# A change to a kernel

A Trainium2 kernel in raw Bass. Each change is traced through the code before it is run; then its result is given, and at the end why.

## The inputs

From the reference program:

~~~python
D_MODEL = 1024
BATCH = 1
SEQ = 256
DEPTH = 1
GRID_W = 64
CTX_LEN = 256
EPS = 1e-6
ROPE_THETA = 10000.0
Q_BLOCK = 128
DIFF_HEADS = 4
DIFF_HEAD_DIM = 64
DIFF_V_DIM = 2 * DIFF_HEAD_DIM
DIFF_WIDTH = DIFF_HEADS * DIFF_V_DIM
DIFF_SCALE = DIFF_HEAD_DIM ** -0.5
MLA_HEADS = 4
MLA_NOPE = 128
MLA_ROPE = 64
MLA_V = 128
MLA_Q_RANK = 256
MLA_KV_RANK = 128
MLA_WIDTH = MLA_HEADS * MLA_V
MLA_SCALE = (MLA_NOPE + MLA_ROPE) ** -0.5
MIX_WIDTH = DIFF_WIDTH + MLA_WIDTH
ROPE_PAIRS = DIFF_HEAD_DIM // 4
IN_SPLITS = (DIFF_HEADS * 2 * DIFF_HEAD_DIM,
             DIFF_HEADS * 2 * DIFF_HEAD_DIM,
             DIFF_HEADS * DIFF_V_DIM,
             MLA_Q_RANK,
             MLA_KV_RANK,
             MLA_ROPE)
IN_COLS = sum(IN_SPLITS)
N_EXPERTS = 32
TOP_K = 4
D_FF = 1024
SWIGLU_LIMIT = 7.0
SWIGLU_ALPHA = 1.702
MOE_BLOCK = 128
POOL_WINDOWS = (2, 4, 8, 16)
POOL_GROUP = D_MODEL // 8
POOL_WIDTH = len(POOL_WINDOWS) * POOL_GROUP
DIL_HEADS_PER_GROUP = 4
S5_CH = 16
def setup_inputs(seed=0):
    out = dict(first_inputs(seed))
    for name, value in second_inputs(seed + 1).items():
        if name != "x":
            out[name + "_2"] = value
    return out
def setup_inputs(seed=0):
    import zlib
    import numpy as np
    out = dict(_drawn_inputs(seed))
    spreads = {}
    factors = {'attn_norm_w': 3.099,
     'q_norm_w': 8.0,
     'kv_norm_w': 8.0,
     'lambda_q1': 3.338,
     'lambda_q2': 200.0,
     'lambda_k2': 3.135,
     'subln_w': 3.532,
     'router_b': 10.663,
     'b1': 8.0,
     'b2': 8.0,
     'attn_norm_g_2': 4.152,
     'pool_scale_2': 6.681,
     's5_a_re_2': 64.0,
     's5_a_im_2': 31.4,
     's5_log_dt_2': 33.096,
     's5_b_re_2': 43.752,
     's5_b_im_2': 44.896,
     's5_c_re_2': 44.16,
     's5_c_im_2': 43.416,
     'ffn_norm_g_2': 13.331,
     'final_norm_g_2': 22.829,
     'rel_bias_2': 3.505}
    for name, (base, spread) in spreads.items():
        noise = np.random.default_rng([zlib.crc32(name.encode()), seed]).standard_normal(out[name].shape)
        drawn = base * np.exp(spread * noise) if base else spread * noise
        out[name] = jnp.asarray(drawn.astype(out[name].dtype))
    for name, factor in factors.items():
        out[name] = (out[name] * factor).astype(out[name].dtype)
    return out
~~~

## The kernel

This version passes the check below. Parts that the changes do not touch are left out, as marked.

~~~python
from contextlib import ExitStack
import concourse.bass as bass
from concourse import mybir
ALU = mybir.AluOpType
ACT = mybir.ActivationFunctionType
F32 = mybir.dt.float32
AX_X = mybir.AxisListType.X
EPS = 1e-6
NS = 8
NX = 5
SLOT = 2048
NE = 32
S = 128
BIG = 1.0e30
PAR = {}
CST = {}
# ... lines 17 to 25 left out
CST_N = _table(CST, [("ident", 128), ("ones", 128), ("rot", 128), ("tri", 128), ("before", 128), ("iota", 2 * S), ("cos", 256), ("sin", 256),
                     ("m01", 384), ("mneg", 384), ("inv", 1024), ("eps", 1)])
class Waits:
    def __init__(self, eng):
        self.eng, self.seen = eng, {}
    def wait_ge(self, sem, value):
        if value > self.seen.get(id(sem), 0):
            self.eng.wait_ge(sem, value)
            self.seen[id(sem)] = value
class Order:
    def __init__(self, waits, sem):
        self.waits, self.sem, self.n = waits, sem, 0
    def count(self, ins):
        ins.then_inc(self.sem, 1)
        self.n += 1
        return self.n
    def wait(self):
        self.waits.wait_ge(self.sem, self.n)
class Group:
    def __init__(self, bank, n, room, use):
        self.bank, self.n, self.room, self.use = bank, n, room, use
class Load:
    def __init__(self, slot, fill, after, src, m, n, rank=None):
        self.slot, self.fill, self.after, self.src, self.m, self.n, self.rank = slot, fill, after, src, m, n, rank
class Plan:
    def __init__(self, slots):
        self.n, self.uses, self.groups, self.parts, self.ticks, self.ups = 0, [0] * 8, {}, {}, {}, {}
        self.slots, self.turn, self.fills, self.spent_at = list(slots), 0, {}, {}
        self.loads, self.weights, self.open = [], {}, {}
# ... lines 55 to 59 left out
    def group(self, key, bank=None, moved=True, parts=1):
        bank = self.next_bank() if bank is None else bank
        self.n += parts
        room = self.uses[bank]
        self.uses[bank] += 1 if moved else 0
        self.groups[key] = Group(bank, self.n, room, self.uses[bank])
        return bank
# ... lines 67 to 78 left out
    def weight(self, key, src, n, per=4):
        k = src.shape[0] // 128
        self.weights[key] = (per, [self.load(src[a * 128:(a + min(per, k - a)) * 128, :], min(per, k - a), n) for a in range(0, k, per)])
    def expert(self, key, src, m, n, rank):
        self.weights[key] = (m, [self.load(src, m, n, rank)])
    def spent(self, key):
        for one in self.weights[key][1]:
            self.spent_at[one.slot] = self.n
def build(nc, I, out):
    ctx = ExitStack()
    with ctx:
        def sb(name, n):
            return ctx.enter_context(nc.sbuf_tensor(name, [128, n], F32))
        def sem(name):
            return ctx.enter_context(nc.semaphore(name))
        ring = sb("ring", NS * SLOT)
        par = sb("par", PAR_N)
        cst = sb("cst", CST_N)
        xT = sb("xT", 2048)
        small = sb("small", 480)
        most = ctx.enter_context(nc.sbuf_tensor("most", [128, 2], mybir.dt.int32))
# ... lines 100 to 103 left out
        PS = ctx.enter_context(nc.psum_tensor("PS", [128, 4096], F32))
# ... lines 105 to 109 left out
        def Pm(name, i=None):
            a, b = PAR[name]
            return par[:, a:b] if i is None else par[:, a + i:a + i + 1]
        at = [0, 0]
        def take(*dims):
            n = 1
            for d in dims:
                n *= d
            a = at[0]
            at[0] += n
            assert at[0] <= AR, at[0]
            v = arena[:, a:a + n]
            if len(dims) == 2:
                v = v.rearrange("p (a b) -> p a b", a=dims[0])
            return v
        def sm(n=1):
            a = at[1]
            at[1] += n
            assert at[1] <= 480
            return small[:, a:a + n]
# ... lines 130 to 135 left out
        eps = cst[:, CST["eps"][0]:CST["eps"][1]]
        ones = C("ones")
        ident = C("ident")
        xv = xT[:, :].rearrange("p (k t) -> p k t", k=8)
        pe_done = sem("pe_done")
        moved = [sem(f"bank_moved{i}") for i in range(8)]
        slot_in = [sem(f"slot_in{i}") for i in range(NS + NX)]
# ... lines 143 to 150 left out
        wr_in, rbrow_in, wrs_ready, x1_square, root_early = sem("wr_in"), sem("rbrow_in"), sem("wrs_ready"), sem("x1_square"), sem("root_early")
        sub_square, sub_diag, b1_zero = sem("sub_square"), sem("sub_diag"), sem("b1_zero")
        b1col = Pm("b1").rearrange("p (e j) -> p e j", e=NE)
        plan = Plan(range(NS))
        plan.rotate(range(8))
        G, T, RMS = plan.groups, plan.ticks, {}
        def psum(key, a=0, b=512):
            g = G[key].bank * 512
            return PS[:, g + a:g + b]
        def rms_plan(key, K, n, bank=None):
# ... lines 161 to 183 left out
        mods = sm(96).rearrange("p (j v) -> p j v", v=2)
# ... lines 185 to 226 left out
        side = [one for m in (1, 2) for one in [("mrow", m, k) for k in range(8)] + [("mcol", m)]]
        sums = {}
# ... lines 229 to 352 left out
            def tile(key, k, a, b):
                per, mine = plan.weights[key]
                one = mine[k // per]
                w.wait_ge(slot_in[one.slot], 16 * one.fill)
                v = slot_view(one.slot)[:, 0:one.m * one.n].rearrange("p (k n) -> p k n", k=one.m)
                return v[:, k % per, a:b]
            def room(g):
                w.wait_ge(moved[g.bank], g.room)
# ... lines 361 to 791 left out
        yacc = take(8, 256)
# ... lines 793 to 812 left out
        route_root, route_dve, route_act, gT_ready = sem("route_root"), sem("route_dve"), sem("route_act"), sem("gT_ready")
# ... lines 814 to 819 stand in the diff
                plan.group(("hm", t, c))
        base = plan.turn % NS
        plan.slots = [NS + i for i in range(NX)] + plan.slots[base:] + plan.slots[:base]
        plan.turn = 0
# ... lines 824 to 827 left out
            plan.group(("pos", t))
# ... lines 829 to 865 stand in the diff
            for i in range(8):
                yield [("phase", i)]
            for k in range(7):
                yield [("power", k)]
# ... lines 870 to 882 stand in the diff
                fixed = x.first and i == 0
                if kind == "pick":
                    p.tick("pick", i)
                elif kind == "gather":
# ... lines 887 to 928 left out
                elif kind == "softmax":
                    p.group(("posT",))
                    p.group(("gT",))
                elif kind == "permute":
                    p.group(("permute",))
# ... lines 934 to 950 stand in the diff
            def room(g):
                w.wait_ge(moved[g.bank], g.room)
# ... lines 953 to 963 left out
# ... lines 964 to 970 stand in the diff
                return PS[:, o + a:o + b]
            def room(g):
                w.wait_ge(x.moved[g.bank], g.room)
            def arrived(key):
# ... lines 975 to 981 stand in the diff
# ... lines 982 to 992 left out
                elif kind == "gates":
                    i = s[1]
                    r0, lanes, first, width = x.units[i]
# ... lines 996 to 1002 left out
                elif kind == "up":
                    _, i, k = s
                    r0, lanes, first, width = x.units[i]
# ... lines 1006 to 1023 left out
                elif kind == "down":
                    i = s[1]
                    r0, lanes, first, width = x.units[i]
# ... lines 1027 to 1101 left out
                elif kind == "bias":
# ... lines 1103 to 1107 left out
                    pe.matmul(bank(s, 0, 384), tabr[0:33, h:h + 1].to_broadcast([33, 128]), hot[0:33, h // 4 * 384:(h // 4 + 1) * 384], start=True, stop=True, skip_group_check=True).then_inc(x.pe_done, 1)
        def scalar_route(act, w):
            g = G["route",]
            w.wait_ge(pe_done, g.n)
            act.activation(r2, psum(("route",), 64, 66), ACT.Sqrt, scale=1.0 / 1024, bias=eps).then_inc(route_root, 1)
            act.dma_start(b2s[0:32, :], I["b2"]).then_inc(b2_in, 16)
# ... lines 1114 to 1116 left out
            for t in range(2):
                for c in range(2):
# ... lines 1119 to 1131 stand in the diff
                    for c in range(2):
# ... lines 1133 to 1142 left out
                elif kind == "up" and s[2] == 7:
                    i = s[1]
                    for c in range(2):
# ... lines 1146 to 1148 left out
                        act.activation(sg[c], gm[c], ACT.Sigmoid, scale=1.702).then_inc(x.gate_sig, 1)
                elif kind == "down":
# ... lines 1151 to 1153 left out
                    act.activation(ysr[:, 512:1024], bank(("down", i, 1)), ACT.Copy).then_inc(x.moved[g.bank], 1)
                elif kind == "flip":
                    i = s[1]
                    for c in range(2):
                        g = g_of["flip", i, c]
                        w.wait_ge(x.pe_done, g.n)
                        act.activation(actT[:, c * 4:c * 4 + 4, :], bank(("flip", i, c)).rearrange("p (a b) -> p a b", a=4), ACT.Copy).then_inc(x.moved[g.bank], 1)
                elif kind == "b2":
                    for c in range(4):
# ... lines 1163 to 1168 stand in the diff
                    w.wait_ge(x.pe_done, g.n)
                    w.wait_ge(skew_out[h % 2], 16 * (h // 2))
                    act.activation(tb[h % 2], bank(s, 0, 384), ACT.Copy).then_inc(x.moved[g.bank], 1)
                    w.wait_ge(x.moved[g.bank], g.use)
                    act.dma_start(skew[h, :, :], tb[h % 2]).then_inc(skew_out[h % 2], 16)
                elif kind == "phase":
                    if s[1] == 0:
                        act.activation(dt, Pm("s5_ldt"), ACT.Exp).then_inc(ph_act, 1)
# ... lines 1177 to 1186 left out
        def vector_route(dve, w, own):
# ... lines 1188 to 1203 left out
            last = [0, 0]
# ... lines 1205 to 1239 left out
            for t in range(2):
                g = G["pos", t]
                w.wait_ge(pe_done, g.n)
# ... lines 1243 to 1256 stand in the diff
                    r0, lanes, first, width = x.units[i]
                    at_of = posm if x.first and i == 0 else posS
                    if i:
                        w.wait_ge(x.pe_done, g_of["gates", i - 1].n)
# ... lines 1261 to 1269 left out
                elif kind == "gates":
                    i = s[1]
                    r0, lanes, first, width = x.units[i]
# ... lines 1273 to 1285 left out
                elif kind == "up" and s[2] == 7:
                    i = s[1]
                    w.wait_ge(x.pe_done, g_of["up", i, 3].n)
                    for c in range(2):
                        if i:
                            w.wait_ge(x.gate_sig, 2 * i - 1 + c)
# ... lines 1292 to 1297 left out
                    for c in range(2):
                        w.wait_ge(x.gate_sig, 2 * i + c + 1)
                        dve.tensor_tensor(um[c], um[c], sg[c], ALU.mult).then_inc(x.acted, 1)
                elif kind == "down":
                    i = s[1]
# ... lines 1303 to 1308 stand in the diff
                        g = g_of["y", i, c]
                        if i:
                            w.wait_ge(x.moved[g_of["y", i - 1, c].bank], g_of["y", i - 1, c].use)
                        elif x.first:
                            w.wait_ge(moved[g_of["b2", c].bank], g_of["b2", c].use)
                        w.wait_ge(x.pe_done, g.n)
                        dve.tensor_tensor(yacc[:, 2 * c:2 * c + 2, :], bank(("y", i, c)).rearrange("p (a b) -> p a b", a=2), yacc[:, 2 * c:2 * c + 2, :], ALU.add).then_inc(x.moved[g.bank], 1)
# ... lines 1316 to 1319 left out
                    own.count(dve.scalar_tensor_tensor(out=krow[0:32, :], in0=bank(("count",), 0, 32)[0:32, :], scalar=32.0, in1=keyrow[0:32, :], op0=ALU.mult, op1=ALU.add))
                    own.count(dve.tensor_scalar(kcol[0:32, :], bank(("count",), 32, 33)[0:32, :], 32.0, keycol[0:32, :], ALU.mult, ALU.add))
                    dve.tensor_copy(ccol[0:32, :], bank(("count",), 32, 33)[0:32, :]).then_inc(moved[g.bank], 1)
# ... lines 1323 to 1360 left out
                    own.count(dve.tensor_copy(posS, bank(("permute",), 0, 64).rearrange("p (a b) -> p a b", a=2)))
                    dve.tensor_copy(gS, bank(("permute",), 64, 128).rearrange("p (a b) -> p a b", a=2)).then_inc(moved[g.bank], 1)
# ... lines 1363 to 1453 left out
        def load_all(sp, w, loads, done, filled):
            known = {}
            for one in loads:
                v = slot_view(one.slot)[:, 0:one.m * one.n].rearrange("p (k n) -> p k n", k=one.m)
                if one.rank is None:
                    w.wait_ge(done, one.after)
                    sp.dma_start(v, one.src.rearrange("(k p) n -> p k n", p=128)).then_inc(filled[one.slot], 16)
                else:
                    if one.rank not in known:
                        w.wait_ge(ids_ready, 1)
                        known[one.rank] = sp.value_load(ids[0:1, one.rank:one.rank + 1], min_val=0, max_val=NE - 1)
                    w.wait_ge(done, one.after)
                    sp.dma_start(v, one.src[bass.ds(known[one.rank], 1), :, :].rearrange("e (k p) n -> p (e k) n", p=128)).then_inc(filled[one.slot], 16)
# ... lines 1467 to 1480 stand in the diff
        dlq, dlk, dlv = take(6, 256), take(6, 256), take(2, 768)
# ... lines 1482 to 1487 left out
        wide = [take(768) for _ in range(2)]
        turned = [take(768) for _ in range(2)]
        mgf = take(2048)
        mg = mgf.rearrange("p (k t) -> p k t", k=8)
# ... lines 1492 to 1498 left out
        dmx, dden = [sm() for _ in range(8)], [sm() for _ in range(8)]
# ... lines 1500 to 1502 left out
        hn = take(8, 256)
# ... lines 1504 to 1510 stand in the diff
        dil_max, dil_exp, dil_p = sem("dil_max"), sem("dil_exp"), sem("dil_p")
# ... lines 1512 to 1516 left out
        POST = []
        def projT_steps(name, c0, tiles):
            for j in range(0, tiles, 2):
                yield [("projT", name, c0, tiles, j)]
# ... lines 1521 to 1527 left out
        def filler_steps():
# ... lines 1529 to 1532 left out
            first = [("poolmix",)]
            for one in gate_steps(2):
                yield first + one
                first = []
            first = [("poolprod",)]
            for f in range(8):
                yield first + [("branch", 0, f)]
                first = []
            yield from gate_steps(1)
        def attention_steps():
# ... lines 1543 to 1546 left out
            first = [("bias_of", 0)]
            for hs in range(4):
                if hs < 3:
                    first.append(("bias_of", hs + 1))
                for i in range(3):
                    for t in range(2):
                        yield first + [("dil", hs, t, i)]
                        first = []
        def recurrence_steps():
            yield [("s5init",)]
            left = []
            for q in range(4):
                for hp in range(2):
                    yield left + [("s5body", q, hp)]
                    left = [("s5out", q, hp)]
                left.append(("s5y", q))
# ... lines 1563 to 1570 stand in the diff
            POST += one
        put(rec)
        for one in projV_steps("sv", 3840, 512):
            POST += one
        for n, one in enumerate(filler_steps()):
# ... lines 1576 to 1581 left out
        for one in rec:
            POST += one
        POST.append(("gelu",))
        for one in att:
# ... lines 1586 to 1590 left out
        POST += [("x2", f) for f in range(8)]
# ... lines 1592 to 1594 left out
        turn_of = {k: -1 for k in ROTS}
# ... lines 1596 to 1603 stand in the diff
            RMS[key] = (q, 8, 256)
# ... lines 1605 to 1615 stand in the diff
                    plan.weight((name, j // 4), w2i[:, c0 + j * 128:c0 + (j + m) * 128], m * 128)
                plan.group(s, from_rot("f"))
                plan.groups[name, j] = plan.groups[name, j + 1] = G[s]
                if j % 4 == 2 or j + 2 >= tiles:
                    plan.spent((name, j // 4))
# ... lines 1621 to 1701 left out
        plan.slots = [6, 7] + plan.slots[base:] + plan.slots[:base]
        plan.turn = 0
# ... lines 1704 to 1719 left out
        for c in range(11):
            plan.weight(("wd", c), I["w_down"][c * 256:(c + 1) * 256, :], 1024, per=2)
            plan.n += 1
# ... lines 1723 to 1728 stand in the diff
        turned_of = {}
        for s in POST:
# ... lines 1731 to 1739 left out
        def tensor_post(pe, w):
            def tile(key, k, a, b):
                per, mine = plan.weights[key]
                one = mine[k // per]
                w.wait_ge(slot_in[one.slot], 16 * one.fill)
                v = slot_view(one.slot)[:, 0:one.m * one.n].rearrange("p (k n) -> p k n", k=one.m)
# ... lines 1746 to 1773 stand in the diff
                    _, name, c0, n, j, t = s
# ... lines 1775 to 1912 left out
                elif kind == "x2":
                    f = s[1]
                    w.wait_ge(mg_ready, plan.ups["mg"])
                    room(G[s])
                    for k in range(8):
# ... lines 1918 to 1924 stand in the diff
# ... lines 1925 to 1932 left out
            for c in range(11):
# ... lines 1934 to 1938 left out
# ... lines 1939 to 1945 stand in the diff
                    if k >= 2:
                        w.wait_ge(sq_spent, q + k - 1)
                    act.activation(tiles[k % 2][:, 0:256], xv[:, k, :], ACT.Square).then_inc(sq_ready, 1)
                w.wait_ge(sq_spent, q + 8)
                act.activation(to, psum(("rms", key), 0, 256), ACT.Sqrt, scale=1.0 / 1024, bias=eps).then_inc(moved[g.bank], 1)
            for i in range(2):
# ... lines 1952 to 1966 stand in the diff
                elif kind == "projV":
# ... lines 1968 to 1970 left out
                    act.activation(proj_dest(name)[:, t, j:j + m], psum(s, 0, m), ACT.Copy).then_inc(moved[g.bank], 1)
# ... lines 1972 to 2034 left out
            for f in range(22):
# ... lines 2036 to 2039 left out
# ... lines 2040 to 2055 stand in the diff
                own.count(dve.reciprocal(r, r))
                own.wait()
# ... lines 2058 to 2070 stand in the diff
                    w.wait_ge(gate_s, n)
                    if bi == 0:
                        dve.tensor_tensor(mg[:, f, :], psum(s, 256, 512), sg, ALU.mult).then_inc(moved[g.bank], 1)
# ... lines 2074 to 2237 left out
            for i in range(4):
                g = G["acc", i]
                dve.tensor_tensor(xv[:, 2 * i:2 * i + 2, :], psum(("acc", i)).rearrange("p (a b) -> p a b", a=2), xv[:, 2 * i:2 * i + 2, :], ALU.add).then_inc(moved[g.bank], 1)
            for i in range(4):
# ... lines 2242 to 2249 stand in the diff
                if s[0] == "s5init":
# ... lines 2251 to 2272 left out
                        pool.dma_start(Tr[hs % 2][:, a, :], rows.rearrange("(p n) -> p n", n=383)[:, 0:256]).then_inc(T_in[hs % 2], 16)
# ... lines 2274 to 2280 stand in the diff
                    for i in range(4):
# ... lines 2282 to 2297 left out
        def tensor(pe):
# ... lines 2299 to 2313 stand in the diff
            w = Waits(dve)
# ... lines 2315 to 2329 stand in the diff
            w = Waits(act)
# ... lines 2331 to 2343 stand in the diff
            w = Waits(pool)
# ... lines 2345 to 2368 stand in the diff
        "router_w": (1024, 32), "router_b": (1, 32), "w1": (32, 1024, 2048), "w2": (32, 1024, 1024), "b2": (32, 1024),
# ... lines 2370 to 2374 left out
def constants():
# ... lines 2376 to 2378 left out
    def put(name, a):
        lo, hi = CST[name]
# ... lines 2381 to 2421 left out
def kernel(**inputs):
# ... lines 2423 to 2429 left out
    def put(name, a):
        lo, hi = PAR[name]
# ... lines 2432 to 2441 left out
    cst, hot = constants()
# ... lines 2443 to 2463 left out
~~~

## The check

Each version is built for the chip and then run in the instruction-level simulator with its race detector on. The run must end, and the outputs must be finite and agree with the reference within bounds. A version can fail by a data race, a semaphore race, a deadlock, NaN or inf, wrong values, a read of memory that it has not written, or a refusal by the build. The simulator fills memory that was never written with NaN and refuses most reads of bytes that still belong to an earlier tile.

## Change 1, to the kernel above

~~~diff
--- before.py
+++ after.py
@@ -814,6 +814,7 @@
         most_ready = sem("most_ready")
         skew_out, tabs_out = [sem(f"skew_out{i}") for i in range(2)], [sem(f"tabs_out{i}") for i in range(4)]
         tabr_one, ph_act, ph_dve, pw_ready = sem("tabr_one"), sem("phase_act"), sem("phase_dve"), sem("powers_ready")
+        fin_attn, fin_sq, fin_r, fin_u = sm(8), sm(16).rearrange("p (k v) -> p k v", v=2), sm(4), sm(2)
         plan.rotate(range(4))
         for t in range(2):
             for c in range(2):
@@ -829,37 +830,41 @@
         MAIN_UNITS = [(0, 1, 0, 128), (16, 4, 0, 32), (4, 2, 0, 64), (6, 2, 0, 64), (1, 1, 0, 128), (20, 4, 0, 32), (8, 2, 0, 64),
                       (2, 1, 0, 128), (24, 4, 0, 32), (10, 2, 0, 64), (12, 2, 0, 64), (3, 1, 0, 128), (28, 4, 0, 32), (14, 2, 0, 64)]
         MORE_UNITS = [(r, 1, 128 if r < 4 else 64, 128) for r in range(16)] + [(4, 2, 192, 64)] + [(r, 4, 32, 32) for r in range(16, 32, 4)]
-        def expert_steps(units, side, sort):
-            last = len(units) - 1
-            yield ("pick", 0)
-            if sort[8]:
+        def expert_steps(lo, hi, side, sort):
+            last = hi - 1
+            yield ("pick", lo)
+            if lo == 0 and sort[8]:
                 yield ("count",)
-            yield ("gather", 0)
-            if sort[8]:
+            yield ("gather", lo)
+            if lo == 0 and sort[8]:
                 yield ("ids",)
-            for i in range(last + 1):
+            for i in range(lo, hi):
                 for k in range(8):
                     yield ("up", i, k)
-                    if i == 0:
+                    if i == lo:
                         yield from sort[k]
+                        if k == 2:
+                            yield ("gates", lo)
+                            yield ("pick", lo + 1)
                     elif k in (2, 4, 6):
                         yield from next(side, [])
-                if i:
+                if i > lo:
                     yield ("down", i - 1)
                 if i < last:
                     yield ("gather", i + 1)
                     yield ("gates", i + 1)
-                if i:
+                if i > lo:
                     yield ("scatter", i - 1)
                 elif sort[8]:
                     yield ("b2",)
                 yield ("flip", i)
                 if i + 2 <= last:
                     yield ("pick", i + 2)
+            if hi == len(MAIN_UNITS):
+                yield from [s for one in side for s in one]
+                yield ("early",)
             yield ("down", last)
             yield ("scatter", last)
-            for one in side:
-                yield from one
         def side_steps():
             for h in range(12):
                 yield [("bias", h)]
@@ -870,13 +875,13 @@
             for q in range(4):
                 yield [("table0", q)]
                 yield [("table", q)]
-        SORT = {k: [] for k in range(9)}
-        SORT[0], SORT[1], SORT[2], SORT[8] = [("softmax",)], [("permute",)], [("gates", 0), ("pick", 1)], [("b2",)]
         PLAIN = {k: [] for k in range(9)}
-        PLAIN[0] = [("gates", 0), ("pick", 1)]
-        def plan_experts(x, p):
+        SORT = dict(PLAIN)
+        SORT[0], SORT[1], SORT[8] = [("softmax",)], [("permute",)], [("b2",)]
+        CUT, LAST = 7, len(MAIN_UNITS) - 1
+        def plan_experts(x, p, steps):
             p.rotate(range(4, 8))
-            for s in x.steps:
+            for s in steps:
                 kind = s[0]
                 i = s[1] if len(s) > 1 else 0
                 r0, lanes, first, width = x.units[i] if kind not in ("bias", "phase", "power", "table", "table0") else (0, 0, 0, 0)
@@ -934,17 +939,23 @@
                 elif kind == "bias":
                     p.group(s)
         class Experts:
-            def __init__(self, units, of_plan, side, sort, first, tag):
+            def __init__(self, units, of_plan, first, tag):
                 self.units, self.plan, self.first = units, of_plan, first
-                self.steps = list(expert_steps(units, iter(side), sort))
-                plan_experts(self, of_plan)
                 self.picked, self.spread = sem("picked" + tag), sem("spread" + tag)
                 self.gate_sig, self.acted = sem("gate_sig" + tag), sem("acted" + tag)
-        EXPERTS = Experts(MAIN_UNITS, plan, side_steps(), SORT, True, "")
-        MAIN_N, MAIN_USES, MAIN_LOADS = plan.n, list(plan.uses), len(plan.loads)
+        EXPERTS = Experts(MAIN_UNITS, plan, True, "")
+        SIDE = side_steps()
+        HEAD_STEPS = list(expert_steps(0, CUT, SIDE, SORT))
+        plan_experts(EXPERTS, plan, HEAD_STEPS)
+        HEAD_N, HEAD_USES, HEAD_LOADS = plan.n, list(plan.uses), len(plan.loads)
+        TAIL_STEPS = list(expert_steps(CUT, len(MAIN_UNITS), SIDE, PLAIN))
+        plan_experts(EXPERTS, plan, TAIL_STEPS)
+        MAIN_N, MAIN_USES = plan.n, list(plan.uses)
         dve_own_more = sem("dve_own_more")
         more = Plan(plan.slots)
-        MORE = Experts(MORE_UNITS, more, [], PLAIN, False, "_more")
+        MORE = Experts(MORE_UNITS, more, False, "_more")
+        MORE_STEPS = list(expert_steps(0, len(MORE_UNITS), iter([]), PLAIN))
+        plan_experts(MORE, more, MORE_STEPS)
         MORE.pe_done, MORE.moved, MORE.slot_in = sem("pe_done_more"), [sem(f"bank_moved_more{i}") for i in range(8)], [sem(f"slot_in_more{i}") for i in range(NS + NX)]
         EXPERTS.pe_done, EXPERTS.moved, EXPERTS.slot_in = pe_done, moved, slot_in
         def tensor_route(pe, w):
@@ -964,7 +975,7 @@
             room(G["pos", 1])
             pe.matmul(psum(("pos", 1), 0, 32), ones, rps[0][:, 0:32], start=True, stop=False, skip_group_check=True)
             pe.matmul(psum(("pos", 1), 0, 32), C("before"), rps[1][:, 0:32], start=False, stop=True, skip_group_check=True).then_inc(pe_done, 1)
-        def tensor_experts(pe, w, x):
+        def tensor_experts(pe, w, x, steps):
             g_of = x.plan.groups
             def bank(key, a=0, b=512):
                 o = g_of[key].bank * 512
@@ -975,7 +986,7 @@
                 one = x.plan.weights[key][1][0]
                 w.wait_ge(x.slot_in[one.slot], 16 * one.fill)
                 return slot_view(one.slot)
-            for s in x.steps:
+            for s in steps:
                 kind = s[0]
                 if kind == "gather":
                     i = s[1]
@@ -1119,13 +1130,13 @@
                     g = G["hm", t, c]
                     w.wait_ge(pe_done, g.n)
                     act.activation(hm[t][:, c * 512:(c + 1) * 512], psum(("hm", t, c)), ACT.Copy, scale=r2[:, t:t + 1]).then_inc(moved[g.bank], 1)
-        def scalar_experts(act, w, own, x):
+        def scalar_experts(act, w, own, x, steps):
             g_of = x.plan.groups
             def bank(key, a=0, b=512):
                 o = g_of[key].bank * 512
                 return PS[:, o + a:o + b]
             dt, th, kk, wc, wsn, lbr, lbi, dn, t1, t2, t3, t4, t5 = phase_t
-            for s in x.steps:
+            for s in steps:
                 kind = s[0]
                 if kind == "gather":
                     i = s[1]
@@ -1163,6 +1174,9 @@
                         g = g_of["b2", c]
                         w.wait_ge(pe_done, g.n)
                         act.activation(yacc[:, 2 * c:2 * c + 2, :], bank(("b2", c)).rearrange("p (a b) -> p a b", a=2), ACT.Copy).then_inc(moved[g.bank], 1)
+                elif kind == "early":
+                    w.wait_ge(x.gate_sig, 2 * LAST + 2)
+                    act.activation(fin_r, eps.to_broadcast([128, 4]), ACT.Sqrt).then_inc(root_early, 1)
                 elif kind == "bias":
                     h = s[1]
                     g = g_of[s]
@@ -1243,14 +1257,14 @@
                 dve.scalar_tensor_tensor(out=posm[:, t, :], in0=psum(("pos", t), 0, 32), scalar=1.0, in1=rps[t][:, 0:32], op0=ALU.add, op1=ALU.mult).then_inc(moved[g.bank], 1)
             for t in range(2):
                 w.wait_ge(moved[G["pos", t].bank], G["pos", t].use)
-        def vector_experts(dve, w, own, x):
+        def vector_experts(dve, w, own, x, steps):
             g_of = x.plan.groups
             def bank(key, a=0, b=512):
                 o = g_of[key].bank * 512
                 return PS[:, o + a:o + b]
             dt, th, kk, wc, wsn, lbr, lbi, dn, t1, t2, t3, t4, t5 = phase_t
             are, aim = Pm("s5_are"), Pm("s5_aim")
-            for s in x.steps:
+            for s in steps:
                 kind = s[0]
                 if kind == "pick":
                     i = s[1]
@@ -1303,6 +1317,24 @@
                     g = g_of["down", i, 0]
                     w.wait_ge(x.pe_done, g_of["down", i, 1].n)
                     dve.tensor_copy(ysr[:, 0:512], bank(("down", i, 0))).then_inc(x.moved[g.bank], 1)
+                elif kind == "early":
+                    for c in range(4):
+                        one = g_of["y", LAST - 1, c]
+                        w.wait_ge(x.moved[one.bank], one.use)
+                    for j in range(8):
+                        own.count(dve.scalar_tensor_tensor(out=xv[:, j, :], in0=yacc[:, j, :], scalar=mods[:, 40 + j, 0:1], in1=xv[:, j, :], op0=ALU.mult, op1=ALU.add))
+                    own.count(dve.tensor_tensor(fin_attn, Pm("fin_w"), Pm("attn2_w"), ALU.mult))
+                    own.count(dve.memset(fin_sq[:, :, 0:1], 1.0))
+                    own.count(dve.tensor_tensor(fin_sq[:, :, 1], Pm("fin_w"), Pm("fin_w"), ALU.mult))
+                elif kind == "scatter" and x.first and s[1] == LAST:
+                    own.wait()
+                    for c in range(4):
+                        g = g_of["y", LAST, c]
+                        w.wait_ge(x.pe_done, g.n)
+                        for q in range(2):
+                            j = 2 * c + q
+                            m = dve.scalar_tensor_tensor(out=xv[:, j, :], in0=bank(("y", LAST, c), q * 256, (q + 1) * 256), scalar=mods[:, 40 + j, 0:1], in1=xv[:, j, :], op0=ALU.mult, op1=ALU.add)
+                        m.then_inc(x.moved[g.bank], 1)
                 elif kind == "scatter":
                     i = s[1]
                     for c in range(4):
@@ -1467,14 +1499,17 @@
         def all_done(w, x):
             w.wait_ge(x.pe_done, x.plan.n)
         def first_done(w):
+            w.wait_ge(pe_done, HEAD_N)
+            for b in range(8):
+                w.wait_ge(moved[b], HEAD_USES[b])
+        def experts_done(w):
             w.wait_ge(pe_done, MAIN_N)
             for b in range(8):
                 w.wait_ge(moved[b], MAIN_USES[b])
         plan.slots, plan.turn = list(range(6)), 0
         at[0] = 0
-        fence_t = sm(4)
-        sqp = [take(256) for _ in range(2)]
-        rf2 = take(256)
+        rows2 = take(2, 256)
+        fin_d = [take(128) for _ in range(4)]
         xn = take(8, 256)
         us = take(4, 256)
         sbq, sbk, sbv = take(4, 256), take(4, 256), take(2, 512)
@@ -1504,7 +1539,7 @@
         hh = take(22, 256)
         gsf = [take(256) for _ in range(3)]
         w2i = I["w_in_2"]
-        fence_sem, xm_ready = sem("fences"), sem("xm_ready")
+        fin_ready, fin_square, fin_root = sem("fin_ready"), sem("fin_square"), sem("fin_root")
         norm_done = sem("norm_done")
         bt_in, ct_in, tab_in, T_in = sem("bt_in"), sem("ct_in"), sem("tab_in"), [sem(f"T_in{i}") for i in range(2)]
         stick_z, stick_s, stick_e, stick_w = sem("stick_z"), sem("stick_s"), sem("stick_e"), sem("stick_w")
@@ -1563,8 +1598,7 @@
             yield left
         def put(it):
             POST.extend(next(it, []))
-        for one in projT_steps("us", 4352, 4):
-            POST += one
+        POST += [("us", 0), ("us", 1), ("norm",), ("us", 2), ("spread",), ("us", 3)]
         rec, att = recurrence_steps(), attention_steps()
         put(rec)
         for one in list(projT_steps("sq", 2816, 4)) + list(projT_steps("sk", 3328, 4)):
@@ -1596,8 +1630,6 @@
         def from_rot(name):
             turn_of[name] += 1
             return ROTS[name][turn_of[name] % len(ROTS[name])]
-        plan.group("fence", 4, moved=False)
-        FENCE = plan.n
         def norm_plan(key):
             q = plan.ups["sq"]
             plan.ups["sq"] = q + 8
@@ -1605,11 +1637,20 @@
             plan.group(("rms", key), plan.next_bank(), parts=0)
             plan.tick("rb", key)
         plan.rotate(range(8))
-        norm_plan("fin")
-        norm_plan("attn2")
         for s in POST:
             kind = s[0]
-            if kind == "projT":
+            if kind == "us":
+                if s[1] == 0:
+                    plan.weight("w_us", w2i[:, 4352:4864], 512)
+                plan.group(s, (0, 1, 5, 6)[s[1]])
+                if s[1] == 3:
+                    plan.spent("w_us")
+            elif kind == "norm":
+                plan.group(s, from_rot("a"))
+            elif kind == "spread":
+                plan.group(("factor",), from_rot("a"))
+                plan.group(s, from_rot("a"))
+            elif kind == "projT":
                 _, name, c0, tiles, j = s
                 if j % 4 == 0:
                     m = min(4, tiles - j)
@@ -1723,6 +1764,8 @@
             plan.groups["wd", c] = plan.n
             plan.spent(("wd", c))
         norm_plan("fin2")
+        xw = mg
+        sqx = [(wide + turned)[k // 3][:, k % 3 * 256:k % 3 * 256 + 256] for k in range(8)]
         wide_of, kinds = {}, [s for s in POST if s[0] in ("stick", "dil") and s[-1] == 0]
         for i, s in enumerate(kinds):
             wide_of[s[:-1]] = i
@@ -1746,28 +1789,52 @@
                 return v[:, k % per, a:b]
             def room(g):
                 w.wait_ge(moved[g.bank], g.room)
+            def normed(k):
+                one = G["factor",]
+                if k < 7:
+                    w.wait_ge(norm_done, k + 1)
+                else:
+                    w.wait_ge(moved[one.bank], one.use)
             def norm_sums(key, tiles):
                 q = RMS[key][0]
                 room(G["rms", key])
                 for k in range(8):
                     w.wait_ge(sq_ready, q + k + 1)
                     pe.matmul(psum(("rms", key), 0, 256), ones, tiles[k % 2][:, 0:256], start=k == 0, stop=k == 7, skip_group_check=True).then_inc(sq_spent, 1)
-            w.wait_ge(fence_sem, 3)
-            for b in range(8):
-                w.wait_ge(moved[b], MAIN_USES[b])
-            pe.matmul(PS[:, 4 * 512:4 * 512 + 1], ones, cst[:, 0:1], start=True, stop=True, skip_group_check=True).then_inc(pe_done, 1)
-            w.wait_ge(xm_ready, 1)
-            norm_sums("fin", sqp)
-            norm_sums("attn2", sqp)
-            w.wait_ge(norm_done, 2)
             for s in POST:
                 kind = s[0]
-                if kind == "projT":
+                if kind == "us":
+                    a = s[1] * 128
+                    room(G[s])
+                    for k in range(8):
+                        w.wait_ge(fin_ready, k + 1)
+                        i = pe.matmul(psum(s, 0, 256), tile("w_us", k, a, a + 128), xw[:, k, :], start=k == 0, stop=k == 7, skip_group_check=True)
+                    i.then_inc(pe_done, 1)
+                elif kind == "norm":
+                    room(G[s])
+                    for t in range(2):
+                        for k in range(8):
+                            w.wait_ge(fin_square, k + 1)
+                            i = pe.matmul(psum(s, 2 * t, 2 * t + 2), sqx[k][:, t * 128:(t + 1) * 128], fin_sq[:, k, :], start=k == 0, stop=k == 7, skip_group_check=True)
+                    i.then_inc(pe_done, 1)
+                elif kind == "spread":
+                    w.wait_ge(fin_root, 4)
+                    room(G["factor",])
+                    for n in range(2):
+                        i = pe.matmul(psum(("factor",), n * 128, (n + 1) * 128), ones, fin_d[n], start=True, stop=True, skip_group_check=True)
+                    i.then_inc(pe_done, 1)
+                    w.wait_ge(fin_root, 6)
+                    room(G[s])
+                    for n in range(4):
+                        i = pe.matmul(psum(s, n * 128, (n + 1) * 128), ones, fin_d[n], start=True, stop=True, skip_group_check=True)
+                    i.then_inc(pe_done, 1)
+                elif kind == "projT":
                     _, name, c0, tiles, j = s
                     room(G[s])
                     for q in range(2):
                         a = (j + q) % 4 * 128
                         for k in range(8):
+                            normed(k)
                             i = pe.matmul(psum(s, q * 256, (q + 1) * 256), tile((name, j // 4), k, a, a + 128), xn[:, k, :], start=k == 0, stop=k == 7, skip_group_check=True)
                     i.then_inc(pe_done, 1)
                 elif kind == "projV":
@@ -1918,7 +1985,7 @@
                         i = pe.matmul(psum(s, 0, 256), tile(("w_out2", f // 4), k, f % 4 * 128, f % 4 * 128 + 128), mg[:, k, :], start=k == 0, stop=k == 7, skip_group_check=True)
                     i.then_inc(pe_done, 1)
             norm_sums("ffn2", sqf)
-            w.wait_ge(norm_done, 3)
+            w.wait_ge(norm_done, 8)
             for f in range(22):
                 s = ("ff", f)
                 room(G[s])
@@ -1939,7 +2006,6 @@
                 i.then_inc(pe_done, 1)
             norm_sums("fin2", sqf)
         def scalar_post(act, w, own):
-            act.activation(fence_t[:, 1:2], eps, ACT.Copy).then_inc(fence_sem, 1)
             def norm_squares(key, tiles, to):
                 q, g = RMS[key][0], G["rms", key]
                 for k in range(8):
@@ -1952,15 +2018,24 @@
                 w.wait_ge(skew_out[i], 96)
             for q in range(4):
                 w.wait_ge(tabs_out[q], 32)
-            w.wait_ge(pe_done, FENCE)
-            w.wait_ge(xm_ready, 1)
-            norm_squares("fin", sqp, rf2)
-            w.wait_ge(norm_done, 1)
-            norm_squares("attn2", sqp, rf2)
+            w.wait_ge(pe_done, MAIN_N)
+            for k in range(8):
+                one = EXPERTS.plan.groups["y", LAST, k // 2]
+                w.wait_ge(moved[one.bank], one.use)
+                act.activation(xw[:, k, :], xv[:, k, :], ACT.Copy, scale=fin_attn[:, k:k + 1]).then_inc(fin_ready, 1)
+            for k in range(8):
+                act.activation(sqx[k], xv[:, k, :], ACT.Square).then_inc(fin_square, 1)
             for s in POST:
                 kind = s[0]
                 g = G.get(s)
-                if kind == "projT":
+                if kind == "norm":
+                    w.wait_ge(fin_root, 1)
+                    w.wait_ge(moved[g.bank], g.use)
+                    act.activation(fin_r, fin_r, ACT.Sqrt).then_inc(fin_root, 1)
+                elif kind == "spread":
+                    w.wait_ge(pe_done, g.n)
+                    act.activation(rows2, psum(s).rearrange("p (a b) -> p a b", a=2), ACT.Copy).then_inc(moved[g.bank], 1)
+                elif kind == "projT":
                     _, name, c0, tiles, j = s
                     w.wait_ge(pe_done, g.n)
                     act.activation(proj_dest(name)[:, j:j + 2, :], psum(s).rearrange("p (a b) -> p a b", a=2), ACT.Copy).then_inc(moved[g.bank], 1)
@@ -2040,16 +2115,10 @@
                 act.activation(gsf[f % 3], psum(("ff", f), 0, 256), ACT.Sigmoid).then_inc(ff_s, 1)
             for i in range(4):
                 w.wait_ge(moved[G["acc", i].bank], G["acc", i].use)
-            w.wait_ge(norm_done, 3)
+            w.wait_ge(norm_done, 8)
             norm_squares("fin2", sqf, rff)
         def vector_post(dve, w, own):
             merged = Order(w, mg_ready)
-            dve.memset(fence_t[:, 0:1], 0.0).then_inc(fence_sem, 1)
-            w.wait_ge(pe_done, FENCE)
-            for j in range(8):
-                i = dve.scalar_tensor_tensor(out=xv[:, j, :], in0=yacc[:, j, :], scalar=mods[:, 40 + j, 0:1], in1=xv[:, j, :], op0=ALU.mult, op1=ALU.add)
-            i.then_inc(xm_ready, 1)
-            w.wait_ge(xm_ready, 1)
             def norm_apply(key, to, wname, r):
                 g = G["rms", key]
                 w.wait_ge(moved[g.bank], g.use)
@@ -2058,13 +2127,44 @@
                 for k in range(8):
                     i = dve.scalar_tensor_tensor(out=to[:, k, :], in0=xv[:, k, :], scalar=Pm(wname, k), in1=r, op0=ALU.mult, op1=ALU.mult)
                 i.then_inc(norm_done, 1)
-            norm_apply("fin", xv, "fin_w", rf2)
-            w.wait_ge(norm_done, 1)
-            norm_apply("attn2", xn, "attn2_w", rf2)
             for s in POST:
                 kind = s[0]
                 g = G.get(s)
-                if kind == "branch":
+                if kind == "norm":
+                    sums = psum(s, 0, 4).rearrange("p (t v) -> p t v", v=2)
+                    w.wait_ge(pe_done, g.n)
+                    w.wait_ge(root_early, 2)
+                    own.count(dve.tensor_scalar(fin_u, sums[:, :, 0], EPS / 1024, EPS * EPS, ALU.mult, ALU.add))
+                    dve.tensor_scalar(fin_r[:, 2:4], sums[:, :, 0], 1.0 / 1024, EPS, ALU.mult, ALU.add).then_inc(fin_root, 1)
+                    own.wait()
+                    dve.scalar_tensor_tensor(out=fin_r[:, 0:2], in0=sums[:, :, 1], scalar=1.0 / 1024, in1=fin_u, op0=ALU.mult, op1=ALU.add).then_inc(moved[g.bank], 1)
+                    w.wait_ge(fin_root, 2)
+                    own.count(dve.reciprocal(fin_r, fin_r))
+                    own.wait()
+                    for n in range(4):
+                        dve.tensor_scalar(fin_d[n], ident, fin_r[:, n:n + 1], None, ALU.mult).then_inc(fin_root, 1)
+                elif kind == "spread":
+                    experts_done(w)
+                    one = G["factor",]
+                    w.wait_ge(pe_done, one.n)
+                    for k in range(8):
+                        i = dve.scalar_tensor_tensor(out=xn[:, k, :], in0=xv[:, k, :], scalar=fin_attn[:, k:k + 1], in1=psum(("factor",), 0, 256), op0=ALU.mult, op1=ALU.mult)
+                        if k < 7:
+                            i.then_inc(norm_done, 1)
+                        else:
+                            i.then_inc(moved[one.bank], 1)
+                    w.wait_ge(moved[one.bank], one.use)
+                    w.wait_ge(moved[g.bank], g.use)
+                    for q in range(3):
+                        one = G["us", q]
+                        w.wait_ge(pe_done, one.n)
+                        dve.tensor_tensor(us[:, q, :], psum(("us", q), 0, 256), rows2[:, 0, :], ALU.mult).then_inc(moved[one.bank], 1)
+                    for k in range(8):
+                        own.count(dve.scalar_tensor_tensor(out=xv[:, k, :], in0=xv[:, k, :], scalar=Pm("fin_w", k), in1=rows2[:, 1, :], op0=ALU.mult, op1=ALU.mult))
+                elif kind == "us" and s[1] == 3:
+                    w.wait_ge(pe_done, g.n)
+                    dve.tensor_tensor(us[:, 3, :], psum(s, 0, 256), rows2[:, 0, :], ALU.mult).then_inc(moved[g.bank], 1)
+                elif kind == "branch":
                     _, bi, f = s
                     n = T["branch", s[1:]]
                     sg = gs[(n - 1) % 3]
@@ -2242,8 +2342,7 @@
                 w.wait_ge(moved[G["acc", i].bank], G["acc", i].use)
             norm_apply("fin2", xv, "fin2_w", rff)
         def pool_post(pool, w, own):
-            pool.memset(fence_t[:, 2:3], 0.0).then_inc(fence_sem, 1)
-            w.wait_ge(pe_done, FENCE)
+            experts_done(w)
             for i in range(2):
                 w.wait_ge(skew_out[i], 96)
             for s in POST:
@@ -2274,7 +2373,8 @@
                 elif s[0] == "poolmix":
                     pa, pb = mgf[:, 0:1024].rearrange("p (a b) -> p a b", a=4), mgf[:, 1024:2048].rearrange("p (a b) -> p a b", a=4)
                     inv = C("inv").rearrange("p (a b) -> p a b", a=4)
-                    w.wait_ge(norm_done, 2)
+                    for q in range(4):
+                        w.wait_ge(pe_done, G["us", q].n)
                     for j in range(4):
                         w.wait_ge(moved[G["pu", j].bank], G["pu", j].use)
                     src = pu
@@ -2299,15 +2399,16 @@
             w = Waits(pe)
             tensor_pre(pe, w)
             tensor_route(pe, w)
-            tensor_experts(pe, w, EXPERTS)
+            tensor_experts(pe, w, EXPERTS, HEAD_STEPS)
             w.wait_ge(most_ready, 1)
             with pe.If(pe.value_load(most[0:1, 0:1], min_val=0, max_val=512) > S):
                 inside = Waits(pe)
                 first_done(inside)
-                tensor_experts(pe, inside, MORE)
+                tensor_experts(pe, inside, MORE, MORE_STEPS)
                 all_done(inside, MORE)
                 for b in range(8):
                     inside.wait_ge(MORE.moved[b], more.uses[b])
+            tensor_experts(pe, w, EXPERTS, TAIL_STEPS)
             tensor_post(pe, w)
         @block.vector
         def vector(dve):
@@ -2315,15 +2416,16 @@
             own = Order(w, dve_own)
             vector_pre(dve, w, own)
             vector_route(dve, w, own)
-            vector_experts(dve, w, own, EXPERTS)
+            vector_experts(dve, w, own, EXPERTS, HEAD_STEPS)
             w.wait_ge(most_ready, 1)
             with dve.If(dve.value_load(most[0:1, 0:1], min_val=0, max_val=512) > S):
                 inside = Waits(dve)
                 first_done(inside)
-                vector_experts(dve, inside, Order(inside, dve_own_more), MORE)
+                vector_experts(dve, inside, Order(inside, dve_own_more), MORE, MORE_STEPS)
                 all_done(inside, MORE)
                 for b in range(4, 8):
                     inside.wait_ge(MORE.moved[b], more.uses[b])
+            vector_experts(dve, w, own, EXPERTS, TAIL_STEPS)
             vector_post(dve, w, own)
         @block.scalar
         def scalar(act):
@@ -2331,13 +2433,14 @@
             own = Order(w, act_own)
             scalar_pre(act, w)
             scalar_route(act, w)
-            scalar_experts(act, w, own, EXPERTS)
+            scalar_experts(act, w, own, EXPERTS, HEAD_STEPS)
             w.wait_ge(most_ready, 1)
             with act.If(act.value_load(most[0:1, 0:1], min_val=0, max_val=512) > S):
                 inside = Waits(act)
                 first_done(inside)
-                scalar_experts(act, inside, own, MORE)
+                scalar_experts(act, inside, own, MORE, MORE_STEPS)
                 all_done(inside, MORE)
+            scalar_experts(act, w, own, EXPERTS, TAIL_STEPS)
             scalar_post(act, w, own)
         @block.gpsimd
         def gpsimd(pool):
@@ -2345,24 +2448,21 @@
             own = Order(w, pool_own)
             pool_pre(pool)
             pool_experts(pool, w, own, EXPERTS)
-            w.wait_ge(most_ready, 1)
-            with pool.If(pool.value_load(most[0:1, 0:1], min_val=0, max_val=512) > S):
-                all_done(Waits(pool), MORE)
             pool_post(pool, w, own)
         @block.sync
         def sync(sp):
             w = Waits(sp)
             sp.dma_start(xv, I["xT"].rearrange("(k p) t -> p k t", p=128)).then_inc(x_in, 16)
             sp.dma_start(ctxT, I["ctxT"].rearrange("(k p) t -> p k t", p=128)).then_inc(ctx_in, 16)
-            load_all(sp, w, plan.loads[:MAIN_LOADS], pe_done, slot_in)
+            load_all(sp, w, plan.loads[:HEAD_LOADS], pe_done, slot_in)
             w.wait_ge(most_ready, 1)
             with sp.If(sp.value_load(most[0:1, 0:1], min_val=0, max_val=512) > S):
                 inside = Waits(sp)
                 first_done(inside)
                 load_all(sp, inside, more.loads, MORE.pe_done, MORE.slot_in)
                 all_done(inside, MORE)
-            load_all(sp, w, plan.loads[MAIN_LOADS:], pe_done, slot_in)
-            w.wait_ge(norm_done, 4)
+            load_all(sp, w, plan.loads[HEAD_LOADS:], pe_done, slot_in)
+            w.wait_ge(norm_done, 9)
             sp.dma_start(out.rearrange("(k p) t -> p k t", p=128), xv).then_inc(out_done, 16)
             w.wait_ge(out_done, 16)
 _RAW = {"w_ada": (1024, 6144), "w_in": (1024, 1984), "w_uq": (256, 768), "w_ukv": (128, 1024), "w_out": (1024, 1024),
~~~

### Trace

1. Hunks in order.
- New `sm` tiles: fin_attn 8, fin_sq 16, fin_r 4, fin_u 2.
- `expert_steps(lo, hi, ...)`: unit range, `gates`/`pick` inside the first unit at k=2, and a new "early" step.
- SORT/PLAIN tables, CUT=7, LAST=13. The plan is split into HEAD (0..6) and TAIL (7..13), with HEAD_N, HEAD_USES and HEAD_LOADS.
- The PE, ACT and DVE expert functions take a step list. ACT gains "early" (fin_r, root_early); DVE gains "early" and a special last scatter into xv.
- The fence, sqp and rf2 are gone; rows2 (512) and fin_d (4x128) come in. New semaphores are fin_ready, fin_square and fin_root.
- POST begins us0, us1, norm, us2, spread, us3; xw aliases mg, sqx aliases wide/turned.
- norm_done targets become 8 and 9. The MORE branch moves between HEAD and TAIL, and the Pool If is removed.

2. Step generation. HEAD, lo=0, hi=7: pick 0, count, gather 0, ids, then up 0 with softmax at k=0, permute at k=1, gates 0 and pick 1 at k=2. The old SORT[2] gave the same order. Then gather 1, gates 1, b2, flip 0, pick 2. Middle unit 3: down 2, gather 4, gates 4, scatter 2, flip 3, pick 5. Unit 6: down 5, scatter 5, flip 6, then down 6, scatter 6. TAIL: pick 7, gather 7, up 7, gates 7 and pick 8 at k=2, and at the end of unit 7 pick 9. Each pick occurs once and in order, so semaphore numbers indexed by i remain sequential. DVE's pick 8 waits on `g_of["gates", 7]`, which PE emits just before it.

3. The shared generator. HEAD takes 6x3=18 side items, TAIL up to 18 more, then `[s for one in side for s in one]` drains the rest. Both lists are built once, HEAD first, and PE, ACT and DVE walk the same lists. `SORT = dict(PLAIN)` followed by key assignment leaves PLAIN empty.

4. Does MORE in the middle collide with TAIL? `first_done` waits HEAD_N and all HEAD_USES. SP loads HEAD_LOADS before the If and the remainder after `all_done(inside, MORE)`, so no TAIL load can land in a slot MORE still reads. DVE waits MORE.moved for 4..7 before TAIL touches yacc. PE waits all eight banks. ACT waits MORE's PE count only, but PE reaches that count only after its own waits on MORE's `acted` and `moved` counts. Pool lost its If, yet its `experts_done` needs MAIN_N, which PE reaches only after MORE.
The body of `pool_experts` is left out, so whether it names `x.steps`, which the class no longer has, is not printed.

5. "early". ACT waits gate_sig 28: 14 units with two increments each, all emitted by ACT in earlier `up` steps. It writes fin_r from eps and increments root_early; DVE waits for 2 before overwriting fin_r. The first increment of root_early is in left-out lines. DVE waits the moved counts of y 12, whose scatter stands earlier in the list, then writes xv from yacc with own.count. At scatter 13, `own.wait()` completes those xv writes and fin_attn and fin_sq. The final sum is xv + mods*(yacc + y13), the same sum as before by distribution. MORE's share of yacc is already in, since it ran before TAIL.

6. Who may still use arena bytes when post writes them? ACT writes xw (mg) and sqx after MAIN_N and the moved count of every y 13 bank, plus skew_out and tabs_out. PE reads are done by MAIN_N. DVE's expert work, including phases, powers and its yacc reads, precedes its y 13 increments because the side drain comes before "early". DVE writes fin_d only after PE's norm group and after fin_root 2, which ACT gives after those same waits. xn and us follow `experts_done`. Pool waits MAIN_N and MAIN_USES: ACT's side work precedes its moved increment for down 13, and DVE's precedes y 13. The removed fence's three touches are thus replaced by ordered increments.

7. Do fin_attn and fin_sq reach their readers? ACT's wait on moved y 13 follows DVE's own.wait, and PE's wait on fin_square follows ACT. Ordered.

8. fin_root by hand. DVE writes fin_r[2:4]: 1. After own.wait on fin_u it writes fin_r[0:2] and increments moved[norm bank]. ACT waits 1 and that moved count, takes Sqrt: 2. DVE waits 2, takes the reciprocal, own.wait, then four diagonals: 3, 4, 5, 6. PE waits 4 for fin_d[0..1] and 6 for all four. Each level has one writer.

9. Arithmetic. sums holds S (ones) and Sw (fin_w squared). r1 = 1/sqrt(S/1024+EPS). The second norm's combined factor is 1/sqrt(Sw/1024 + EPS*(S/1024+EPS)), and fin_u is exactly S*EPS/1024+EPS*EPS. `ones` times a diagonal spreads each token's value over partitions; columns 0:256 are the factor and 256:512 are r1. xn uses fin_w*attn2_w*factor, us gets rows2[0], xv gets fin_w*r1. Correct.

10. PSUM and deadlock. norm's two t groups run in one bank one after the other; the second start clears written bits but not data, as the Trainium skill states. The us groups hold banks 0, 1, 5, 6 until DVE's spread. If rotation "a" used those banks, room(norm) would wait on a us evacuation that needs spread, a cycle. ROTS is left out, so this is not shown. Otherwise PE, ACT and DVE wait downward in one order. Each DVE operation has at most one PSUM tensor input.

11. xv and aliases. DVE overwrites xv after ACT's spread increment, which follows all ACT reads of xv. Pool reuses mgf after waiting all four us groups on pe_done, which ends PE's xw reads. sqx is read only by norm, before any POST score group. sqx indices reach (7//3=2, 256:512), inside 768.

12. norm_done. Spread gives 7 (k=7 increments moved instead), ffn2 gives 8, fin2 gives 9; PE, ACT and SP wait 8, 8, 9. `normed(7)` waits factor's moved count. sq counters for ffn2 go on from the earlier `plan.ups["sq"]` consistently, because both norm_plan calls were removed together with their matmuls and squares.

13. Space. w_us is 2 loads of 4x512=2048, one SLOT each. small grows by 26 floats net and the post arena by 256 floats per partition; neither total can be formed from printed lines.

14. Weighing. No printed line gives a fault. The riskiest new access is ACT's early write of xw and sqx over expert memory without the fence; `w.wait_ge(pe_done, MAIN_N)` and `w.wait_ge(moved[one.bank], one.use)` close it. Residual risk lies in left-out ROTS, the `small` total and pool_experts. The forecast is that it passes.

Verdict before the run: it passes the check (chance of passing: 77 in 100).

### Result

The version passed the check.

## Why change 1 passed

A near version failed with a data race:

~~~text
PsumBankConflict: PSUM bank conflict (core 0): Activation READ(PS) and the earlier DVE READ(PS) both use PSUM bank 3, partitions 0-31, and nothing orders them: the earlier instruction is DVE instruction #601 and engine Activation is only synchronized with DVE instructions through #593.
[cut]
~~~

From that version to this one (the hunks that bear on the fault; 5 others are left out):

~~~diff
--- before.py
+++ after.py
@@ -1649,4 +1649,5 @@
                 plan.group(s, from_rot("a"))
             elif kind == "spread":
+                plan.group(("factor",), from_rot("a"))
                 plan.group(s, from_rot("a"))
             elif kind == "projT":
@@ -1812,4 +1819,9 @@
                     i.then_inc(pe_done, 1)
                 elif kind == "spread":
+                    w.wait_ge(fin_root, 4)
+                    room(G["factor",])
+                    for n in range(2):
+                        i = pe.matmul(psum(("factor",), n * 128, (n + 1) * 128), ones, fin_d[n], start=True, stop=True, skip_group_check=True)
+                    i.then_inc(pe_done, 1)
                     w.wait_ge(fin_root, 6)
                     room(G[s])
@@ -2134,7 +2146,13 @@
                 elif kind == "spread":
                     experts_done(w)
-                    w.wait_ge(pe_done, g.n)
+                    one = G["factor",]
+                    w.wait_ge(pe_done, one.n)
                     for k in range(8):
-                        dve.scalar_tensor_tensor(out=xn[:, k, :], in0=xv[:, k, :], scalar=fin_attn[:, k:k + 1], in1=psum(s, 0, 256), op0=ALU.mult, op1=ALU.mult).then_inc(norm_done, 1)
+                        i = dve.scalar_tensor_tensor(out=xn[:, k, :], in0=xv[:, k, :], scalar=fin_attn[:, k:k + 1], in1=psum(("factor",), 0, 256), op0=ALU.mult, op1=ALU.mult)
+                        if k < 7:
+                            i.then_inc(norm_done, 1)
+                        else:
+                            i.then_inc(moved[one.bank], 1)
+                    w.wait_ge(moved[one.bank], one.use)
                     w.wait_ge(moved[g.bank], g.use)
                     for q in range(3):
~~~

The easiest break is in the two readers of the spread result. ACT copies all 512 columns into `rows2` after only `w.wait_ge(pe_done, g.n)`. DVE reads the factor eight times to make `xn`.

In the near version both read one group's bank. DVE used `in1=psum(s, 0, 256)` after the same PE count, and waited for ACT's `moved` only after those reads. The message names an Activation read and a DVE read of bank 3, and says Activation knew DVE only through #593 against #601. The pair is likely ACT's `rows2` copy and the last `xn` read; the gap of eight fits the eight reads.

The passing version plans `plan.group(("factor",), from_rot("a"))`, multiplies it separately, and DVE reads `psum(("factor",), 0, 256)`. ACT reads only the spread group. `ROTS` is not printed, but either case is safe: with two banks the reads never meet; with one, `room(G[s])` makes PE wait for the eighth read's increment of `moved[one.bank]`, and ACT waits for that PE group.

The rule is in the message and the Trainium skill's PSUM page: ScalarE and VectorE reads of one bank and quadrant collide even as reads, with wrong data and an error. The chip was not run.

The trace in hindsight. The forecast was right, but its reasons missed the real risk: no step asked whether ACT and DVE read one bank together in `spread`. Step 9 only notes the column layout, and step 14 names the early `xw` write as riskiest.

Step 10 is false: "The us groups hold banks 0, 1, 5, 6 until DVE's spread". Groups 0 to 2 hold banks 0, 1 and 5 until then; group 3, in bank 6, is issued after `spread` and drained in its own step. Before `norm` only banks 0 and 1 are held.

Step 6 is also false where it says that ACT writes `xw` after "the moved count of every y 13 bank": the loop waits for the bank of `k // 2` only, so `xw[:, 0, :]` follows the first y 13 count alone, and `sqx` follows all four. The order still holds: ACT's wait on `pe_done` for `MAIN_N` comes before every `xw` write, and the wait for the bank of `k // 2` covers DVE's write of the `xv[:, k, :]` that ACT reads.

Steps 4, 10 and 13 left `pool_experts`, `ROTS` and the space totals open; the pass settles them for this run.

To carry over. When one PSUM result is handed to both ACT and DVE, check that each reads a bank or a quadrant the other is not reading, or that a semaphore orders the two reads; a shared wait on the matmul orders neither against the other.
